# Two modulated layers: gated memory, stick-breaking attention, product-key experts

A Trainium2 kernel in raw Bass, and a series of changes to it. Each change is traced through the code, then its result is given.

The kernel streams weight tiles through a ring of four SBUF slots. The scalar engine rounds each tile into `w_hi`, the vector or GpSimd engine subtracts to get `w_lo`, and the tensor engine multiplies both parts into one of four PSUM banks. Semaphores such as `tile_done`, `split_lo` and `emptied_sem` order the ring, and `link` makes an engine wait for one of its own instructions. Modulation columns are computed beside this: `ada_load(n)` brings row `2 * DC + n` of `ada` into slot `n % 2` of `ada_w` on the scalar queue, and `ada_dot` on the vector engine reduces it into one column of `mod`. A load waits through `ada_used` for the dot that last used its slot, and a dot waits on `ada0` or `ada1` for its load; the biased columns then feed `scol`, `g1p` and the norm shifts.

## The inputs

The reference program's inputs, by name, type and shape:

~~~text
x: float32 [1, 512, 1024]
c: float32 [1, 1024]
l0_ada_w: float32 [1024, 6144]
l0_ada_b: float32 [6144]
l0_norm_mix: float32 [1024]
l0_w_in: float32 [1024, 3592]
l0_b_igate: float32 [4]
l0_b_fgate: float32 [4]
l0_conv_w: float32 [3, 512]
l0_mlstm_norm: float32 [512]
l0_w_out: float32 [1024, 1024]
l0_norm_ffn: float32 [1024]
l0_peer_wq: float32 [1024, 2048]
l0_peer_k1: float32 [128, 128]
l0_peer_k2: float32 [128, 128]
l0_peer_u: float32 [16384, 1024]
l0_peer_v: float32 [16384, 1024]
l1_ada_w: float32 [1024, 6144]
l1_ada_b: float32 [6144]
l1_norm_mix: float32 [1024]
l1_w_qkv: float32 [1024, 3072]
l1_q_norm: float32 [64]
l1_k_norm: float32 [64]
l1_w_out: float32 [1024, 1024]
l1_norm_ffn: float32 [1024]
l1_peer_wq: float32 [1024, 2048]
l1_peer_k1: float32 [128, 128]
l1_peer_k2: float32 [128, 128]
l1_peer_u: float32 [16384, 1024]
l1_peer_v: float32 [16384, 1024]
~~~

## The kernel

This version passes the check below. Parts that the changes do not touch are left out, as marked.

~~~python
from contextlib import ExitStack
import concourse.bass as bass
from concourse import mybir
F32 = mybir.dt.float32
F32R = mybir.dt.float32r
BF16 = mybir.dt.bfloat16
U32 = mybir.dt.uint32
ALU = mybir.AluOpType
ACT = mybir.ActivationFunctionType
AX_X = mybir.AxisListType.X
ds = bass.ds
P = 128
SEQ = 512
D = 1024
DC = D // P
EPS = 1e-6
CH = SEQ // P
HEADS = 4
SB_HEADS = 16
HD = D // SB_HEADS
PH = 8
TOPK = 16
NKEYS = 128
GROUP = 8
NGROUP = NKEYS // GROUP
V_TURNS = (NGROUP - 4) // 2
UNIT = 2
U_EARLY = 30
QUAD = 4
FETCHED = 64
DENSE_T = SEQ - FETCHED
PICKS = PH * TOPK * FETCHED // P
U_ROWS, V_ROWS = 2, 4
QUADS = DENSE_T // QUAD
QUAD_FROM = U_EARLY * DC + 12
LOW_AHEAD = 2
BATCH = 64
NBATCH = DENSE_T // BATCH
BATCH_QUADS = BATCH // QUAD
def quad_step(q):
    return QUAD_FROM + 16 * q // 3
U_GATED = quad_step(QUADS - 1) // DC + 1
FIRST_UNIT_AT = U_GATED + 3
V_FETCH_AT = 2 + PICKS - (NKEYS - U_GATED - 1)
V_FETCH_AT = -(-V_FETCH_AT // GROUP) * GROUP
LOWEST = -3.0e38
MASKED = -1.0e30
HEADS_FROM = 13
ADA_FROM = 6
NO_SIGN = 0x7FFFFFFF
N_IN = 29
N_OUT = DC
N_WQ = 2 * PH
N_DENSE = 2 * NKEYS
N_QKV = 3 * DC
IN0 = 0
OUT0 = IN0 + N_IN
WQ0 = OUT0 + N_OUT
DENSE0 = WQ0 + N_WQ
QKV1 = DENSE0 + N_DENSE
OUT1 = QKV1 + N_QKV
WQ1 = OUT1 + N_OUT
DENSE1 = WQ1 + N_WQ
N_TILES = DENSE1 + N_DENSE
WQ = (WQ0, WQ1)
DENSE = (DENSE0, DENSE1)
OUTP = (OUT0, OUT1)
RING = 4
LEAD = 3
ADA = 6 * DC
def evacuators():
    dense = "a" * NKEYS + "d" * NKEYS
    layer = "d" * N_OUT + "a" * N_WQ + dense
    return "a" * N_IN + layer + "a" * N_QKV + layer
COUNTS = {"scores": N_WQ, "sc": N_WQ, "ranked": N_WQ, "gate_arg": 1, "gate_exp": 1, "ex": 3, "ex_tp": 3,
          "exT": 3, "hot": QUADS, "one": QUADS, "g_mm": QUADS, "g_hi": QUADS, "g_out": QUADS, "stored0": 16 * ((NBATCH + 1) // 2), "stored1": 16 * (NBATCH // 2), "picked": 3, "shift": 1,
          "h_rows": 1, "u_row": 16 * PICKS // U_ROWS, "v_row": 16 * PICKS // V_ROWS, "dotted": PICKS, "z_gel": 1,
          "added": PICKS,
          "gel_stored": 16 * (NKEYS // 4), "unit": 16 * NKEYS // UNIT, "product": NKEYS, "a_hi": NKEYS,
          "acted": NKEYS}
NORMS = ("n0", "f0", "n1", "f1")
NORM_COUNTS = {"sq": DC, "acc": DC, "sum": 1, "var": 1, "std": 1, "diag": 2, "rstd": 1, "y": DC, "hi": DC, "lo": DC}
SHIFT = {"n0": (0, 0), "f0": (0, 3 * DC), "n1": (1, 0), "f1": (1, 3 * DC)}
def counted(layer):
    return {name: n * layer for name, n in COUNTS.items()}
def normed(tag, name):
    return NORMS.index(tag) * NORM_COUNTS[name]
ADA_OUT = (4 * DC, 8 * DC)
ADA_V = 6 * DC
EVAC = evacuators()
assert len(EVAC) == N_TILES
def emptied(kind, t):
    return EVAC[:t + 1].count(kind)
def build(nc, stream, x_t, c, ada, ada_b, gains, gate_b, conv_w, mnorm, keys, qk_norm, u0, v0, u1, v1, out_t):
    ctx = ExitStack()
    base = -(-nc.sbuf_base // 64) * 64
    limit = nc.sbuf_usable_end
    place = [base]
    def sb(name, shape, dt=F32):
        size = mybir.dt.size(dt)
        for n in shape[1:]:
# ... lines 102 to 104 left out
        assert place[0] <= limit, (name, place[0], limit)
        return t
    ident = sb("ident", [P, P])
    identb = sb("identb", [P, P], BF16)
# ... lines 109 to 117 left out
    iota = sb("iota", [P, P])
    mod = sb("mod", [P, 2, ADA])
    adab = sb("adab", [P, 2, ADA])
    gain = sb("gain", [P, 4, DC])
    scol = sb("scol", [P, 4, DC])
    g1p = sb("g1p", [P, 4, DC])
    gateb = sb("gateb", [HEADS, 2])
    convw = sb("convw", [P, HEADS, 3])
# ... lines 126 to 142 left out
    KB = 1024
# ... lines 144 to 243 left out
    g_dram = [nc.dram_tensor(f"g_dram{l}", (NBATCH, P, NKEYS, BATCH), F32, kind="Internal").ap()
              for l in range(2)]
    gel_dram = [nc.dram_tensor(f"gel_dram{l}", (NKEYS, P, DENSE_T), F32, kind="Internal").ap() for l in range(2)]
    bank = [ctx.enter_context(nc.psum_tensor(f"bank{i}", [P, SEQ], F32)) for i in range(RING)]
    gbank = [ctx.enter_context(nc.psum_tensor(f"gbank{i}", [P, QUAD, 2, NKEYS], F32)) for i in range(2)]
    misc = [gbank[i // 2][:, 2 * (i % 2):2 * (i % 2) + 2].rearrange("p t n e -> p (t n e)") for i in range(4)]
    sems = {}
    def S(name):
        if name not in sems:
            sems[name] = ctx.enter_context(nc.semaphore(name))
        return sems[name]
# ... lines 255 to 257 left out
    def wait(eng, sem, value):
        if isinstance(value, int) and value <= 0:
            return
        eng.wait_ge(sem, value)
    def zq(h, j, n):
        b = (bank, misc)[h % 2][min(j, 2)]
        return b[:, 0:P] if j == 3 else b[:, n * P:]
    def obank(h):
        return (bank, misc)[h % 2][3]
# ... lines 267 to 270 left out
        def load(i, s):
            sp_.dma_start(raw[:, s, :], stream[ds(i * RING + s, 1), :, :].rearrange("a p n -> p (a n)")
                          ).then_inc(landed[s], 16)
# ... lines 274 to 288 left out
    def _(pool):
        def link(ins, n=[0]):
            n[0] += 1
            ins.then_inc(S("pool_link"), 1)
            pool.wait_ge(S("pool_link"), n[0])
# ... lines 294 to 316 left out
        def low(t, off=0):
            s = t % RING
            pool.wait_ge(split_hi, t + 1 + off)
            pool.tensor_tensor(w_lo[:, s, :], raw[:, s, :], w_hi[:, s, :].bitcast(F32),
                               ALU.subtract).then_inc(split_lo, 1)
        def lows(first, end):
            wait(pool, split_lo, first)
            rounds = (end - first) // RING
            with pool.Fori(0, rounds) as i:
# ... lines 326 to 350 left out
    def _(act):
        def high(t, off=0):
            if t >= N_TILES:
                return
            s = t % RING
            act.wait_ge(landed[s], 16 * (t // RING + 1) + off * (16 // RING))
            wait(act, tile_done, t - RING + 1 + off)
            act.activation(w_hi[:, s, :], raw[:, s, :], ACT.Copy).then_inc(split_hi, 1)
        def link(ins, n=[0]):
            n[0] += 1
            ins.then_inc(S("act_link"), 1)
            act.wait_ge(S("act_link"), n[0])
        def square(tag, k, x_ready):
            act.wait_ge(*x_ready)
            wait(act, S("norm_acc"), normed(tag, "acc") + k - 1)
            act.activation(sq[:, k % 2, :], xT[:, k, :], ACT.Square).then_inc(S("norm_sq"), 1)
        small_in = [(xT[:], x_t), (cvec[:], c.partition_broadcast(P))]
        act.dma_start(small_in[0][0], small_in[0][1]).then_inc(S("x_landed"), 16)
        act.dma_start(small_in[1][0], small_in[1][1]).then_inc(S("c_landed"), 16)
        def ada_load(n, off=0):
            wait(act, S("ada_used"), n - 1 + off)
            src = ada[ds(2 * DC + n + off, 1), :, :].rearrange("a p n -> p (a n)")
            act.dma_start(ada_w[:, n % 2, :], src).then_inc(S(f"ada{n % 2}"), 16)
# ... lines 374 to 379 left out
        for t in range(RING):
            high(t)
        ada_load(0)
        ada_load(1)
        def norm(tag):
            l, part = SHIFT[tag]
            act.wait_ge(S("norm_var"), normed(tag, "var") + 1)
            act.activation(root_mean[:], root_mean[:], ACT.Sqrt).then_inc(S("norm_std"), 1)
            for k in range(DC):
                act.wait_ge(S("norm_y"), normed(tag, "y") + k + 1)
                act.activation(h_hi[:, k, :], hw[:, k, :], ACT.Identity, bias=mod[:, l, part + k:part + k + 1]
                               ).then_inc(S("norm_hi"), 1)
        norm("n0")
        def row_log():
            act.wait_ge(S("row_abs"), 1)
            act.preload_act_table_set("natural_log_exp_and_others")
            link(act.activation(t1[:], t1[:], ACT.Exp, scale=-1.0))
            act.activation(t1[:], t1[:], ACT.Ln, bias=1.0).then_inc(S("row_ln"), 1)
# ... lines 398 to 423 left out
        for m in range(N_IN):
# ... lines 425 to 427 left out
            if ADA_FROM <= m < ADA_FROM + 15:
                ada_load(2 * (m - ADA_FROM) + 2)
                ada_load(2 * (m - ADA_FROM) + 3)
            act.wait_ge(tile_done, t + 1)
            b = bank[t % RING]
# ... lines 433 to 440 left out
            elif which == 6:
                act.activation(oT[:, k, :], b[:], ACT.Sigmoid).then_inc(e, 1)
            else:
                act.activation((kT, vT, cbT, ccT, chT)[which - 1][:, k, :], b[:], ACT.Copy).then_inc(e, 1)
            if m == 1:
# ... lines 446 to 450 left out
        def mixed(h):
            act.wait_ge(S("mix"), h + 1)
            act.activation(h_hi[:, h, :], qT[:, h, :], ACT.Copy).then_inc(S("mix_hi"), 1)
        high(OUT0 + LEAD)
        for k in range(HEADS):
            act.wait_ge(S("conv"), k + 1)
            act.activation(h_hi[:, HEADS + k, :], chT[:, k, :], ACT.Copy).then_inc(S("conv_hi"), 1)
        for h in range(HEADS - 1):
            mixed(h)
        head_work(HEADS - 1, 3)
        mixed(HEADS - 1)
        def projected_out(layer):
            for m in range(N_OUT):
                t = OUTP[layer] + m
                if m or layer:
                    high(t + LEAD)
                for n in range(2):
                    ada_load(ADA_OUT[layer] + 2 * m + n)
                square(f"f{layer}", m, (emptied_sem["d"], emptied("d", t)))
        def peer(layer):
            past = counted(layer)
            norm(f"f{layer}")
            def scores_out(m):
                act.wait_ge(S("scores"), past["scores"] + m + 1)
                act.activation(sc[:, m, :, :], misc[m % 2][:].rearrange("p (c n) -> p c n", c=CH),
                               ACT.Copy).then_inc(S("sc"), 1)
            for m in range(N_WQ):
                t = WQ[layer] + m
                high(t + LEAD)
                act.wait_ge(tile_done, t + 1)
# ... lines 481 to 499 left out
            for n in range(4):
                u_tile(n)
            first = 24
            with act.Fori(0, (first - 4) // 4) as i:
                for n in range(4, 8):
                    u_tile(n, i * 4)
            for n in range(first, first + 4):
                u_tile(n)
            act.wait_ge(S("gate_arg"), past["gate_arg"] + 1)
            act.activation(ex[:, 2, :, :], ex[:, 2, :, :], ACT.Exp).then_inc(S("gate_exp"), 1)
            for n in range(first + 4, U_EARLY):
                u_tile(n)
            act.wait_ge(S("ex_tp"), past["ex_tp"] + 3)
            for n in range(3):
                act.activation(exT[:, n, :], misc[n][:], ACT.Copy).then_inc(S("exT"), 1)
            def gates_high(q):
                b, o = q // BATCH_QUADS, QUAD * (q % BATCH_QUADS)
                act.wait_ge(S("g_mm"), past["g_mm"] + q + 1)
                if b >= 2 and o == 0:
                    act.wait_ge(S(f"stored{b % 2}"), past[f"stored{b % 2}"] + 16 * (b // 2))
                act.activation(stage[:, b % 2, :, o:o + QUAD], gbank[q % 2][:, :, 0].rearrange("p t e -> p e t"),
                               ACT.Copy).then_inc(S("g_hi"), 1)
            def store_batch(b):
                act.wait_ge(S("g_out"), past["g_out"] + BATCH_QUADS * (b + 1))
                act.dma_start(g_dram[layer][b].rearrange("p e t -> p (e t)"),
                              stage[:, b % 2, :, :].rearrange("p e t -> p (e t)")).then_inc(S(f"stored{b % 2}"), 16)
            def load_unit(u, off=0):
                if not isinstance(off, int) or u >= 2:
                    act.wait_ge(S("acted"), past["acted"] + UNIT * (u - 1) + off * UNIT)
                b = u % 2
                act.dma_start(gates[:, b, :, :, :], g_dram[layer].rearrange("b p e t -> p b e t")[
                    :, :, ds(u * UNIT + off * UNIT, UNIT), :]).then_inc(S(f"unit{b}"), 16)
                act.dma_start(gin[:, b, :, :], gel_dram[layer].rearrange("e p t -> p e t")[
                    :, ds(u * UNIT + off * UNIT, UNIT), :]).then_inc(S(f"unit{b}"), 16)
            def a_high(n, off=0):
                x = gin[:, n // UNIT % 2, n % UNIT, :]
                act.wait_ge(S("product"), past["product"] + n + 1 + off)
                act.activation(a_hi[:, n // GROUP % 2, n % GROUP, :], x, ACT.Copy).then_inc(S("a_hi"), 1)
# ... lines 538 to 545 left out
                    for s in range(4):
                        act.wait_ge(stored[s], past["gel_stored"] + 16 * (2 * GROUP // 4))
                    for u in range(2):
                        load_unit(u)
                j = n - FIRST_UNIT_AT - 1
                if 0 <= j < GROUP // UNIT:
                    if j:
                        load_unit(j + 1)
                    for m in range(UNIT * j, UNIT * j + UNIT):
                        a_high(m)
            for s in range(4):
                act.wait_ge(stored[s], past["gel_stored"] + 16 * (NKEYS // 4))
            def v_tiles(g, i=0, turn=0):
                for k in range(GROUP):
                    high(t0 + NKEYS + g * GROUP + k + LEAD, i * 16 if turn else 0)
                    u = ((g + 1) * GROUP + k) // UNIT + 1
                    if k % UNIT == 0 and (turn or u < NKEYS // UNIT):
                        load_unit(u, i * (2 * GROUP // UNIT) if turn else 0)
                    if turn or g < NGROUP - 1:
                        a_high((g + 1) * GROUP + k, i * 16 if turn else 0)
                    if layer == 0 and k == 0:
                        ada_load(ADA_V + g)
                    if layer == 0 and not turn and g == NGROUP - 1:
                        square("n1", k, (emptied_sem["d"], emptied("d", t0 + NKEYS + g * GROUP + k)))
            for g in range(NGROUP):
                if g * GROUP == V_FETCH_AT:
                    act.wait_ge(S("dotted"), past["dotted"] + PICKS)
                    act.activation(z[:], z[:], ACT.Gelu).then_inc(S("z_gel"), 1)
                v_tiles(g)
        projected_out(0)
        peer(0)
        norm("n1")
        def root(m):
            act.wait_ge(S("qk_var"), m + 1)
            act.activation(qrs[:], qrs[:], ACT.Sqrt).then_inc(S("qk_std"), 1)
        def v_out(k):
            act.wait_ge(S("av_tp"), k + 1)
            act.activation(av[:, :, k * P:(k + 1) * P], misc[k % 2][:].rearrange("p (c n) -> p c n", c=CH),
                           ACT.Copy).then_inc(S("av_out"), 1)
        for m in range(N_QKV):
            t = QKV1 + m
            high(t + LEAD)
            act.wait_ge(tile_done, t + 1)
            if m < 2 * DC:
                wait(act, S("qk_done"), m - 1)
                act.activation(qsq[:, m % 2, :], bank[t % RING][:], ACT.Square)
                act.activation(qf[:, m % 2, :], bank[t % RING][:], ACT.Copy
                               ).then_inc(emptied_sem["a"], 1)
            else:
                if m < 2 * DC + 2:
                    act.wait_ge(S("qk_done"), m - 1)
                wait(act, S("av_tp"), m - 2 * DC - 1)
                act.activation(qf[:, m % 2, :], bank[t % RING][:], ACT.Copy
                               ).then_inc(emptied_sem["a"], 1)
            if 1 <= m <= 2 * DC:
# ... lines 601 to 607 left out
        def sticks(h):
            for j in range(CH):
                act.wait_ge(S("z_abs"), CH * h + j + 1)
                zs = sp[:, h % 2, j, j * P:]
                act.activation(zs, zs, ACT.Exp, scale=-1.0).then_inc(S("z_exp"), 1)
                act.wait_ge(S("z_exp"), CH * h + j + 1)
                act.activation(zs, zs, ACT.Ln, bias=1.0).then_inc(S("z_ln"), 1)
# ... lines 615 to 620 left out
        def weights(h):
            for j in range(CH):
                act.wait_ge(S("logw"), CH * h + together[j])
                wait(act, S("att_out"), h)
                act.activation(att[:, j, j * P:], zq(h, j, j), ACT.Exp).then_inc(S("att"), 1)
        def mixed(h):
            o = HD * (h % 2)
            act.wait_ge(S("att_out"), h + 1)
            act.activation(h_hi[o:o + HD, h // 2, :], obank(h)[o:o + HD, :], ACT.Copy
                           ).then_inc(S("o_hi"), 1)
# ... lines 631 to 647 left out
    def _(pe):
        def tile(t, hi, lo, off=0, ready=None, width=SEQ, more=None):
            b = bank[t % RING]
            pe.wait_ge(split_lo, t + 1 + off)
# ... lines 652 to 666 left out
        def h_tile(t, **kw):
            tile(t, lambda k: h_hi[:, k, :], lambda k: h_lo[:, k, :], **kw)
        def u_tile(t, **kw):
            tile(t, lambda k: h_hi[:, k, 0:DENSE_T], lambda k: h_lo[:, k, 0:DENSE_T], width=DENSE_T, **kw)
        def norm(tag):
            pe.wait_ge(S("norm_acc"), normed(tag, "acc") + DC)
            for k in range(CH):
                last = pe.matmul(misc[0][:, k:k + 1], acc[:, k * P:(k + 1) * P], mean[:], start=True, stop=True)
            last.then_inc(S("norm_sum"), 1)
            for n in range(2):
                pe.wait_ge(S("norm_diag"), normed(tag, "diag") + n + 1)
                last = pe.matmul(misc[1][:], ones_r[:], diag[:, n].rearrange("p c t -> p (c t)"), start=(n == 0),
                                 stop=(n == 1))
            last.then_inc(S("norm_rstd"), 1)
        def begin(t):
            pe.wait_ge(split_lo, t + 1)
            if t >= RING:
                pe.wait_ge(emptied_sem[EVAC[t - RING]], emptied(EVAC[t - RING], t - RING))
        def highs(t, k, first):
            w = slice(k * P, (k + 1) * P)
            pe.matmul(bank[t % RING][:], w_hi[:, t % RING, w], h_hi[:, k, :], start=first, stop=False)
            pe.matmul(bank[t % RING][:], w_lo[:, t % RING, w], h_hi[:, k, :], start=False, stop=False)
        def lows(t, k, last):
            mm = pe.matmul(bank[t % RING][:], w_hi[:, t % RING, k * P:(k + 1) * P], h_lo[:, k, :], start=False,
                           stop=last)
            if last:
                mm.then_inc(tile_done, 1)
# ... lines 694 to 797 left out
        def mixed_high(k):
            if k < HEADS:
                pe.wait_ge(S("mix_hi"), k + 1)
            else:
                pe.wait_ge(S("conv_hi"), k - HEADS + 1)
        def mixed_low(k):
            if k < HEADS:
                pe.wait_ge(S("mix_lo"), k + 1)
            else:
                pe.wait_ge(S("conv_lo"), k - HEADS + 1)
# ... lines 808 to 810 left out
        def peer(layer):
# ... lines 812 to 868 left out
            def gate_quads(n):
                def before(k):
                    if n * DC + k in quad_at:
                        gate_quad(quad_at[n * DC + k])
                return before
# ... lines 874 to 877 left out
            def add_fetched(k):
# ... lines 879 to 883 left out
                return more
            def v_tiles(g, i=0, turn=0):
                pe.wait_ge(S("acted"), past["acted"] + GROUP * (g + 1) + (i * 16 if turn else 0))
                last = not turn and g == NGROUP - 1
                if last:
                    pe.wait_ge(S("added"), past["added"] + PICKS)
                for k in range(GROUP):
                    tile(t0 + NKEYS + g * GROUP + k, lambda b: a_hi[:, g % 2, b, :],
                         lambda b: a_lo[:, g % 2, b, :], off=i * 16 if turn else 0, width=DENSE_T,
                         more=add_fetched(k) if last else None)
            v_tiles(0)
            with pe.Fori(0, V_TURNS) as i:
                for half in range(2):
                    v_tiles(1 + half, i, 1)
            for g in range(1 + 2 * V_TURNS, NGROUP):
                v_tiles(g)
        peer(0)
        norm("n1")
        def square_sums(m):
            pe.wait_ge(emptied_sem["a"], emptied("a", QKV1 + m))
            wait(pe, S("qk_var"), m - 1)
            pe.matmul(misc[2 + m % 2][:], halfones[:], qsq[:, m % 2, :], start=True, stop=True
                      ).then_inc(S("qk_ss"), 1)
# ... lines 907 to 926 left out
        def logits(h):
            o, m = HD * (h % 2), h // 2
            for j in range(CH):
                if 2 <= h and j < 3:
                    pe.wait_ge(S("att"), CH * (h - 2) + together[j])
                pe.matmul(zq(h, j, j), ak[o:o + HD, m, j * P:(j + 1) * P], aq[o:o + HD, m, j * P:],
# ... lines 933 to 935 left out
                if j != 2:
                    last.then_inc(S("z"), 2 if j == 3 else 1)
        def log_weights(h):
            pe.wait_ge(S("sp_hi"), CH * (h + 1))
            pe.wait_ge(S("sp_lo"), CH * (h + 1))
            for j in range(CH):
# ... lines 942 to 947 left out
                if j != 2:
                    last.then_inc(S("logw"), 2 if j == 3 else 1)
        def weighted(h):
            o = HD * (h % 2)
# ... lines 952 to 967 left out
        pe.wait_ge(S("o_lo"), SB_HEADS)
        for m in range(N_OUT):
            h_tile(OUT1 + m)
        peer(1)
    @block.vector
    def _(dve):
        links = [0]
        def link(ins):
            links[0] += 1
            ins.then_inc(S("dve_link"), 1)
            dve.wait_ge(S("dve_link"), links[0])
        def ada_dot(n, dst, off=0):
            s = n % 2
            dve.wait_ge(S(f"ada{s}"), 16 * (n // 2 + 1) + (off * 8))
            dve.tensor_tensor_reduce(ada_w[:, s, :], ada_w[:, s, :], cvec[:], 1.0, 0.0, ALU.mult, ALU.add,
                                     dst).then_inc(S("ada_used"), 1)
        def mod_dot(n):
            ada_dot(n, mod[:, 1, n - 4 * DC:n - 4 * DC + 1])
        def biased(first, end):
            return dve.tensor_tensor(mod[:, 1, first:end], mod[:, 1, first:end], adab[:, 1, first:end], ALU.add)
        def columns(n, l, part):
            return dve.scalar_tensor_tensor(out=scol[:, n, :], in0=mod[:, l, part + DC:part + 2 * DC], scalar=1.0,
                                     in1=gain[:, n, :], op0=ALU.add, op1=ALU.mult)
        def add_square(tag, k):
            dve.wait_ge(S("norm_sq"), normed(tag, "sq") + k + 1)
            if k == 0:
                dve.tensor_copy(acc[:], sq[:, 0, :]).then_inc(S("norm_acc"), 1)
            else:
                dve.wait_ge(S("norm_acc"), normed(tag, "acc") + k)
                dve.tensor_tensor(acc[:], acc[:], sq[:, k % 2, :], ALU.add).then_inc(S("norm_acc"), 1)
        def root(tag):
            dve.wait_ge(S("norm_sum"), normed(tag, "sum") + 1)
            dve.tensor_scalar(root_mean[:], misc[0][:, 0:CH], EPS, None, ALU.add).then_inc(S("norm_var"), 1)
            dve.wait_ge(S("norm_std"), normed(tag, "std") + 1)
            link(dve.reciprocal(root_mean[:], root_mean[:]))
            wide = [P, CH, P]
            spread = (ident[:].unsqueeze(1).to_broadcast(wide), root_mean[:].unsqueeze(2).to_broadcast(wide))
            dve.tensor_tensor(diag[:, 0], *spread, ALU.mult).then_inc(S("norm_diag"), 1)
            link(dve.tensor_tensor(acc[:].rearrange("p (c t) -> p c t", c=CH), *spread, ALU.mult))
            dve.wait_ge(S("norm_diag"), normed(tag, "diag") + 1)
            dve.tensor_tensor(diag[:, 1], acc[:].rearrange("p (c t) -> p c t", c=CH), diag[:, 0].bitcast(F32),
                              ALU.subtract).then_inc(S("norm_diag"), 1)
            dve.wait_ge(S("norm_rstd"), normed(tag, "rstd") + 1)
        def norm(tag, n):
            l, part = SHIFT[tag]
            for k in range(DC):
                dve.scalar_tensor_tensor(out=hw[:, k, :], in0=xT[:, k, :], scalar=scol[:, n, k:k + 1], in1=misc[1][:],
                                         op0=ALU.mult, op1=ALU.mult).then_inc(S("norm_y"), 1)
            for k in range(DC):
                dve.wait_ge(S("norm_y"), normed(tag, "y") + k + 1)
                dve.wait_ge(S("norm_hi"), normed(tag, "hi") + k + 1)
                dve.scalar_tensor_tensor(out=h_lo[:, k, :], in0=hw[:, k, :], scalar=mod[:, l, part + k:part + k + 1],
                                         in1=h_hi[:, k, :].bitcast(F32), op0=ALU.add, op1=ALU.subtract
                                         ).then_inc(S("norm_lo"), 1)
        def x_update(t, m, n, off=0, width=SEQ):
            dve.wait_ge(tile_done, t + 1 + off)
            if emptied("d", t) > DC:
                dve.wait_ge(emptied_sem["d"], emptied("d", t) - DC + off)
            x = xT[:, m, 0:width]
            dve.scalar_tensor_tensor(out=x, in0=bank[t % RING][:, 0:width], scalar=g1p[:, n, m:m + 1],
                                     in1=x, op0=ALU.mult, op1=ALU.add
                                     ).then_inc(emptied_sem["d"], 1)
# ... lines 1030 to 1032 left out
        dve.wait_ge(S("small_landed"), 16 * 7)
        link(dve.tensor_scalar(qkn[:, 0:1], qkn[:, 0:1], float(HD) ** -0.5, None, ALU.mult))
        root("n0")
        def first_low(k):
            dve.wait_ge(S("norm_hi"), normed("n0", "hi") + k + 1)
            dve.scalar_tensor_tensor(out=h_lo[:, k, :], in0=hw[:, k, :], scalar=mod[:, 0, k:k + 1],
                                     in1=h_hi[:, k, :].bitcast(F32), op0=ALU.add, op1=ALU.subtract
                                     ).then_inc(S("norm_lo"), 1)
        for k in range(DC):
            dve.wait_ge(S(f"ada_first{k}"), 16)
            for n in range(2):
                last = dve.tensor_tensor_reduce(ada_first[:, k, n, :], ada_first[:, k, n, :], cvec[:], 1.0, 0.0,
                                                ALU.mult, ALU.add, mod[:, 0, n * DC + k:n * DC + k + 1])
            link(last)
            dve.tensor_tensor(mod[:, 0, k:k + 1], mod[:, 0, k:k + 1], adab[:, 0, k:k + 1], ALU.add)
            link(dve.tensor_tensor(mod[:, 0, DC + k:DC + k + 1], mod[:, 0, DC + k:DC + k + 1],
                                   adab[:, 0, DC + k:DC + k + 1], ALU.add))
            link(dve.scalar_tensor_tensor(out=scol[:, 0, k:k + 1], in0=mod[:, 0, DC + k:DC + k + 1], scalar=1.0,
                                          in1=gain[:, 0, k:k + 1], op0=ALU.add, op1=ALU.mult))
            dve.scalar_tensor_tensor(out=hw[:, k, :], in0=xT[:, k, :], scalar=scol[:, 0, k:k + 1], in1=misc[1][:],
                                     op0=ALU.mult, op1=ALU.mult).then_inc(S("norm_y"), 1)
            if k:
                first_low(k - 1)
        first_low(DC - 1)
        dve.wait_ge(emptied_sem["a"], 1)
        dve.tensor_scalar(li[:], li[:], gateb[:, 0:1], None, ALU.add)
        link(dve.tensor_scalar(lf[:], lf[:], gateb[:, 1:2], None, ALU.add))
        dve.tensor_scalar(t1[:].bitcast(U32), lf[:].bitcast(U32), NO_SIGN, None, ALU.bitwise_and
                          ).then_inc(S("row_abs"), 1)
        H = P // 2
# ... lines 1063 to 1069 left out
        def scan(buf, op):
            for n in range(7):
                a, b, w = n % 2, (n + 1) % 2, 1 << n
                link(dve.tensor_tensor(buf[:, b, :, H:], buf[:, a, :, H:], buf[:, a, :, H - w:H + P - w], op))
# ... lines 1074 to 1087 left out
        dve.tensor_tensor(emrow[:], mrow[:], bsum, ALU.add).then_inc(S("row_m"), 1)
        def first_ada(n):
            ada_dot(n, mod[:, 0, 2 * DC + n:2 * DC + n + 1])
        for n in range(4):
# ... lines 1092 to 1104 left out
        def by_chunk(ap):
            return ap.rearrange("p (c n) -> p c n", c=CH)
        def head_work(h, step):
            w0, w1, w2, hm = pt[:], qw[:, h, :], den_w[:, h, :], qT[:, h, :]
            if step == 0:
                dve.wait_ge(S("k_tp"), h + 1)
                for k in range(CH - 1):
                    last = dve.tensor_scalar(k_nat[:, k, :], misc[2][:, k * P:(k + 1) * P],
                                             gcols[:, 1, k, h:h + 1], None, ALU.mult)
                last.then_inc(S("kw"), 1)
                dve.wait_ge(S("m_mm"), h + 1)
                link(dve.tensor_tensor(by_chunk(w0), by_chunk(misc[0][:]),
                                       gcols[:, 0, :, h:h + 1].to_broadcast([P, CH, P]), ALU.subtract))
                dve.tensor_scalar(w0, w0, 0.0, None, ALU.max).then_inc(S("d_arg"), 1)
                dve.wait_ge(S("d_exp"), h + 1)
                dve.wait_ge(S("qk_mm"), h + 1)
# ... lines 1121 to 1123 left out
            elif step == 1:
# ... lines 1125 to 1128 left out
                for k in range(1, CH - 1):
                    src = misc[3][:, 2 * P:] if k == 1 else misc[0][:, 0:2 * P]
                    last = dve.scalar_tensor_tensor(out=state[:, k, :], in0=state[:, k - 1, :],
                                                    scalar=decay_b[:, h, k:k + 1], in1=src, op0=ALU.mult,
# ... lines 1133 to 1136 left out
            elif step == 2:
# ... lines 1138 to 1142 left out
                dve.tensor_tensor(hm, misc[2][:], w2, ALU.mult).then_inc(S("hm"), 1)
            else:
                dve.wait_ge(S("hm"), h + 1)
                dve.wait_ge(S("hm_ss"), h + 1)
# ... lines 1147 to 1157 left out
        def mix(h):
            dve.wait_ge(emptied_sem["a"], N_IN - HEADS + h + 1)
            dve.scalar_tensor_tensor(out=qT[:, h, :], in0=qT[:, h, :], scalar=mnormc[:, h:h + 1],
                                     in1=oT[:, h, :], op0=ALU.mult, op1=ALU.mult).then_inc(S("mix"), 1)
        def mix_low(h):
            dve.wait_ge(S("mix"), h + 1)
            dve.wait_ge(S("mix_hi"), h + 1)
            dve.tensor_tensor(h_lo[:, h, :], qT[:, h, :], h_hi[:, h, :].bitcast(F32), ALU.subtract
                              ).then_inc(S("mix_lo"), 1)
        def convolve(k):
            dve.wait_ge(emptied_sem["a"], 22 + k)
            u, y = ccT[:, k, :], chT[:, k, :]
            link(dve.tensor_tensor(u, ccT[:, k, :], chT[:, k, :], ALU.mult))
            link(dve.tensor_scalar(y, u, convw[:, k, 2:3], None, ALU.mult))
            for n in (1, 2):
                link(dve.scalar_tensor_tensor(out=chT[:, k, n:], in0=ccT[:, k, 0:SEQ - n],
# ... lines 1174 to 1176 left out
        for m in range(11, N_IN):
            if m < ADA_FROM + 16:
                for n in (2 * (m - ADA_FROM), 2 * (m - ADA_FROM) + 1):
                    first_ada(n)
            if N_IN - HEADS < m:
                mix(m - N_IN + HEADS - 1)
# ... lines 1183 to 1186 left out
        mix(HEADS - 1)
        mix_low(HEADS - 1)
        dve.wait_ge(S("ada_used"), 4 * DC)
        link(dve.tensor_tensor(mod[:, 0, 2 * DC:], mod[:, 0, 2 * DC:], adab[:, 0, 2 * DC:], ALU.add))
        columns(1, 0, 3 * DC)
        dve.tensor_scalar(g1p[:, 0, :], mod[:, 0, 2 * DC:3 * DC], 1.0, None, ALU.add)
        link(dve.tensor_scalar(g1p[:, 1, :], mod[:, 0, 5 * DC:6 * DC], 1.0, None, ALU.add))
        def output(layer):
            for m in range(N_OUT):
                x_update(OUTP[layer] + m, m, 2 * layer)
                if m:
                    add_square(f"f{layer}", m - 1)
                if layer and m == 5:
                    link(biased(4 * DC, 5 * DC))
                    columns(3, 1, 3 * DC)
                if m < N_OUT - 1:
                    for n in range(2):
                        mod_dot(ADA_OUT[layer] + 2 * m + n)
            add_square(f"f{layer}", N_OUT - 1)
            root(f"f{layer}")
        def peer(layer):
            past = counted(layer)
            norm(f"f{layer}", 2 * layer + 1)
            for n in range(2 * N_OUT - 2, 2 * N_OUT):
                mod_dot(ADA_OUT[layer] + n)
            if layer:
                dve.wait_ge(S("ada_used"), 10 * DC)
                link(biased(5 * DC, 6 * DC))
                dve.tensor_scalar(g1p[:, 3, :], mod[:, 1, 5 * DC:6 * DC], 1.0, None, ALU.add)
            def step(instructions):
                for ins in instructions:
                    last = ins()
                link(last)
            def top16(values, spare, v, i):
                r = range(CH)
                step([lambda c=c: dve.max(v(c)[:, 0:8], values(c)) for c in r])
                step([lambda c=c: dve.max_index(i(c)[:, 0:8], v(c)[:, 0:8], values(c)) for c in r] +
                     [lambda c=c: dve.match_replace(spare(c), v(c)[:, 0:8], values(c), LOWEST) for c in r])
                step([lambda c=c: dve.max(v(c)[:, 8:16], spare(c)) for c in r])
                return [lambda c=c: dve.max_index(i(c)[:, 8:16], v(c)[:, 8:16], spare(c)) for c in r]
            def rank(m):
                h, half = m // 2, m % 2
# ... lines 1229 to 1245 left out
            dve.tensor_tensor(ex[:, 2, :, :, :], topv[:], topv[:, :, :, 0:1].to_broadcast([P, CH, PH, TOPK]),
                              ALU.subtract).then_inc(S("gate_arg"), 1)
            dve.tensor_scalar(pos[:, 0], topi[:], 4, None, ALU.logical_shift_right)
            link(dve.tensor_scalar(pos[:, 1], topi[:], TOPK - 1, None, ALU.bitwise_and))
            dve.tensor_copy(posf[:], pos[:])
            link(dve.tensor_copy(i16f[:], i16[:]))
# ... lines 1252 to 1281 left out
            dve.wait_ge(S("exT"), past["exT"] + 3)
            link(dve.tensor_copy(part, exT[:, 2, :]))
            link(dve.tensor_tensor(exT[:, 3, :], exT[:, 2, :], part.bitcast(F32), ALU.subtract))
            link(dve.tensor_copy(exT[:, 2, :], part.bitcast(F32)))
            def low(t, off=0):
                s = t % RING
                dve.wait_ge(split_hi, t + 1 + off)
                dve.tensor_tensor(w_lo[:, s, :], raw[:, s, :], w_hi[:, s, :].bitcast(F32),
                                  ALU.subtract).then_inc(split_lo, 1)
# ... lines 1291 to 1313 left out
            for n in range(U_EARLY, U_GATED):
                low(DENSE[layer] + n + LOW_AHEAD)
                while q < QUADS and quad_step(q) < (n + 1) * DC:
                    if q + 2 < QUADS:
                        one_hots(q + 2)
# ... lines 1319 to 1327 left out
            def add_row(j):
                if j == 0:
                    dve.wait_ge(S("z_gel"), past["z_gel"] + 1)
                    link(dve.tensor_tensor(share[:], share[:], z[:], ALU.mult))
                row = v_rows[:, j % V_ROWS, :]
                dve.wait_ge(S(f"v_row{j % V_ROWS}"), past["v_row"] + 16 * (j // V_ROWS + 1))
                if j == 0:
                    add = dve.tensor_scalar(fetched[:], row, share[:, 0:1], None, ALU.mult)
                else:
                    dve.wait_ge(S("added"), past["added"] + j)
                    add = dve.scalar_tensor_tensor(out=fetched[:], in0=row, scalar=share[:, j:j + 1], in1=fetched[:],
                                                   op0=ALU.mult, op1=ALU.add)
                add.then_inc(S("added"), 1)
# ... lines 1341 to 1347 left out
                                  gates[:, u % 2, :, j, :], ALU.mult).then_inc(S("product"), 1)
            def a_low(n, off=0):
                hi, lo = a_hi[:, n // GROUP % 2, n % GROUP, :], a_lo[:, n // GROUP % 2, n % GROUP, :]
                dve.wait_ge(S("a_hi"), past["a_hi"] + n + 1 + off)
                dve.tensor_tensor(lo, gin[:, n // UNIT % 2, n % UNIT, :], hi.bitcast(F32), ALU.subtract
                                  ).then_inc(S("acted"), 1)
            def fetched_row(tile):
                if tile < PICKS:
                    dot(tile)
                add = tile - (NKEYS - U_GATED - 1) - V_FETCH_AT
                if 0 <= add < PICKS:
                    add_row(add)
            def v_tiles(g):
                for k in range(GROUP):
                    n, v = (g + 1) * GROUP + k, g * GROUP + k
                    if v + LOW_AHEAD < NKEYS:
                        low(DENSE[layer] + NKEYS + v + LOW_AHEAD)
                    if n < NKEYS:
                        product(n)
                    fetched_row(NKEYS - U_GATED - 1 + v)
                    if n < NKEYS:
                        a_low(n)
                    x_update(DENSE[layer] + NKEYS + v, k, 2 * layer + 1, width=SEQ if g == NGROUP - 1 else DENSE_T)
                    if layer == 0 and g == NGROUP - 1 and k:
                        add_square("n1", k - 1)
                    if layer == 0 and k == 1:
                        mod_dot(ADA_V + g)
            for n in range(U_GATED, NKEYS):
                low(DENSE[layer] + n + LOW_AHEAD)
                if n > U_GATED:
                    fetched_row(n - U_GATED - 1)
                m = UNIT * (n - FIRST_UNIT_AT - 1)
                if 0 <= m < GROUP:
                    for j in range(UNIT):
                        product(m + j)
                    for j in range(UNIT):
                        a_low(m + j)
            for g in range(NGROUP):
                v_tiles(g)
        output(0)
        peer(0)
        add_square("n1", DC - 1)
        root("n1")
        link(biased(0, 2 * DC))
        link(columns(2, 1, 0))
        norm("n1", 2)
        for m in range(2 * DC):
            dve.wait_ge(S("qk_ss"), m + 1)
            dve.tensor_scalar(qrs[:], misc[2 + m % 2][:], 1.0 / HD, EPS, ALU.mult, ALU.add
                              ).then_inc(S("qk_var"), 1)
            dve.wait_ge(S("qk_std"), m + 1)
            link(dve.reciprocal(qrs[:], qrs[:]))
            which, k = divmod(m, DC)
            dve.scalar_tensor_tensor(out=(aq, ak)[which][:, k, :], in0=qf[:, m % 2, :],
                                     scalar=qkn[:, which:which + 1], in1=qrs[:], op0=ALU.mult, op1=ALU.mult
                                     ).then_inc(S("qk_done"), 1)
            dve.wait_ge(S("qk_done"), m + 1)
        dve.wait_ge(S("ada_used"), ADA_OUT[1])
        link(biased(2 * DC, 4 * DC))
        dve.tensor_scalar(g1p[:, 2, :], mod[:, 1, 2 * DC:3 * DC], 1.0, None, ALU.add)
        def sticks(h):
            if h >= 2:
                dve.wait_ge(S("sp_lo"), CH * (h - 1))
            for j in range(CH):
                dve.wait_ge(S("z"), CH * h + together[j])
                dve.tensor_scalar(sp[:, h % 2, j, j * P:].bitcast(U32), zq(h, j, j).bitcast(U32),
                                  NO_SIGN, None, ALU.bitwise_and).then_inc(S("z_abs"), 1)
            for j in range(CH):
                dve.wait_ge(S("z_ln"), CH * h + j + 1)
                dve.scalar_tensor_tensor(out=sp[:, h % 2, j, j * P:], in0=zq(h, j, j), scalar=0.0,
                                         in1=sp[:, h % 2, j, j * P:], op0=ALU.max, op1=ALU.add
                                         ).then_inc(S("sp"), 1)
        def stick_lows(h):
# ... lines 1421 to 1442 left out
def kernel(**inputs):
# ... lines 1444 to 1447 left out
    def tiles(w):
        return w.reshape(DC, P, -1, P).transpose(2, 1, 0, 3).reshape(-1, P, D)
    def expert_tiles(u, v):
        ut = u.reshape(P, NKEYS, DC, P).transpose(1, 3, 2, 0).reshape(NGROUP, GROUP, P, D)
        vt = v.reshape(P, NGROUP, GROUP, DC, P).transpose(1, 3, 0, 2, 4).reshape(NGROUP, DC, P, D)
        return [ut.reshape(-1, P, D), vt.reshape(-1, P, D)]
    def col(v, n=D):
        return v.reshape(n // P, P).T
    w_in = a["l0_w_in"]
    W = HEADS * P
# ... lines 1458 to 1481 left out
    args = [nc.dram_tensor(k + "_dram", v.shape, F32, kind="ExternalInput").ap() for k, v in data.items()]
    out_t = nc.dram_tensor("out_dram", (P, DC, SEQ), F32, kind="ExternalOutput").ap()
    build(nc, *args, out_t)
    r = run(nc, [{k + "_dram": v for k, v in data.items()}], core_ids=[0])
    return r.results[0]["out_dram"].transpose(2, 1, 0).reshape(1, SEQ, D)
~~~

## The check

Each version is built for the chip and then run in the instruction-level simulator with its race detector on. The run must end, and the outputs must be finite and agree with the reference within bounds. A version can fail by a data race (a PSUM bank conflict among them), a semaphore race, a deadlock, NaN or inf, wrong values, a read of memory that it has not written, or a refusal by the build. The simulator fills memory that was never written with NaN and refuses most reads of bytes that still belong to an earlier tile.

## Change 1, to the kernel above

~~~diff
--- before.py
+++ after.py
@@ -85,8 +85,6 @@
     return {name: n * layer for name, n in COUNTS.items()}
 def normed(tag, name):
     return NORMS.index(tag) * NORM_COUNTS[name]
-ADA_OUT = (4 * DC, 8 * DC)
-ADA_V = 6 * DC
 EVAC = evacuators()
 assert len(EVAC) == N_TILES
 def emptied(kind, t):
@@ -464,8 +462,6 @@
                 t = OUTP[layer] + m
                 if m or layer:
                     high(t + LEAD)
-                for n in range(2):
-                    ada_load(ADA_OUT[layer] + 2 * m + n)
                 square(f"f{layer}", m, (emptied_sem["d"], emptied("d", t)))
         def peer(layer):
             past = counted(layer)
@@ -564,7 +560,7 @@
                     if turn or g < NGROUP - 1:
                         a_high((g + 1) * GROUP + k, i * 16 if turn else 0)
                     if layer == 0 and k == 0:
-                        ada_load(ADA_V + g)
+                        ada_load(4 * DC + g)
                     if layer == 0 and not turn and g == NGROUP - 1:
                         square("n1", k, (emptied_sem["d"], emptied("d", t0 + NKEYS + g * GROUP + k)))
             for g in range(NGROUP):
@@ -585,6 +581,9 @@
         for m in range(N_QKV):
             t = QKV1 + m
             high(t + LEAD)
+            if m < 2 * DC:
+                ada_load(4 * DC + NGROUP + 2 * m)
+                ada_load(4 * DC + NGROUP + 2 * m + 1)
             act.wait_ge(tile_done, t + 1)
             if m < 2 * DC:
                 wait(act, S("qk_done"), m - 1)
@@ -981,10 +980,6 @@
             dve.wait_ge(S(f"ada{s}"), 16 * (n // 2 + 1) + (off * 8))
             dve.tensor_tensor_reduce(ada_w[:, s, :], ada_w[:, s, :], cvec[:], 1.0, 0.0, ALU.mult, ALU.add,
                                      dst).then_inc(S("ada_used"), 1)
-        def mod_dot(n):
-            ada_dot(n, mod[:, 1, n - 4 * DC:n - 4 * DC + 1])
-        def biased(first, end):
-            return dve.tensor_tensor(mod[:, 1, first:end], mod[:, 1, first:end], adab[:, 1, first:end], ALU.add)
         def columns(n, l, part):
             return dve.scalar_tensor_tensor(out=scol[:, n, :], in0=mod[:, l, part + DC:part + 2 * DC], scalar=1.0,
                                      in1=gain[:, n, :], op0=ALU.add, op1=ALU.mult)
@@ -1196,23 +1191,11 @@
                 x_update(OUTP[layer] + m, m, 2 * layer)
                 if m:
                     add_square(f"f{layer}", m - 1)
-                if layer and m == 5:
-                    link(biased(4 * DC, 5 * DC))
-                    columns(3, 1, 3 * DC)
-                if m < N_OUT - 1:
-                    for n in range(2):
-                        mod_dot(ADA_OUT[layer] + 2 * m + n)
             add_square(f"f{layer}", N_OUT - 1)
             root(f"f{layer}")
         def peer(layer):
             past = counted(layer)
             norm(f"f{layer}", 2 * layer + 1)
-            for n in range(2 * N_OUT - 2, 2 * N_OUT):
-                mod_dot(ADA_OUT[layer] + n)
-            if layer:
-                dve.wait_ge(S("ada_used"), 10 * DC)
-                link(biased(5 * DC, 6 * DC))
-                dve.tensor_scalar(g1p[:, 3, :], mod[:, 1, 5 * DC:6 * DC], 1.0, None, ALU.add)
             def step(instructions):
                 for ins in instructions:
                     last = ins()
@@ -1371,7 +1354,7 @@
                     if layer == 0 and g == NGROUP - 1 and k:
                         add_square("n1", k - 1)
                     if layer == 0 and k == 1:
-                        mod_dot(ADA_V + g)
+                        ada_dot(4 * DC + g, mod[:, 1, g:g + 1])
             for n in range(U_GATED, NKEYS):
                 low(DENSE[layer] + n + LOW_AHEAD)
                 if n > U_GATED:
@@ -1388,10 +1371,13 @@
         peer(0)
         add_square("n1", DC - 1)
         root("n1")
-        link(biased(0, 2 * DC))
+        dve.wait_ge(S("ada_used"), 4 * DC + NGROUP)
+        link(dve.tensor_tensor(mod[:, 1, 0:2 * DC], mod[:, 1, 0:2 * DC], adab[:, 1, 0:2 * DC], ALU.add))
         link(columns(2, 1, 0))
         norm("n1", 2)
         for m in range(2 * DC):
+            for n in (2 * m, 2 * m + 1):
+                ada_dot(4 * DC + NGROUP + n, mod[:, 1, 2 * DC + n:2 * DC + n + 1])
             dve.wait_ge(S("qk_ss"), m + 1)
             dve.tensor_scalar(qrs[:], misc[2 + m % 2][:], 1.0 / HD, EPS, ALU.mult, ALU.add
                               ).then_inc(S("qk_var"), 1)
@@ -1402,9 +1388,11 @@
                                      scalar=qkn[:, which:which + 1], in1=qrs[:], op0=ALU.mult, op1=ALU.mult
                                      ).then_inc(S("qk_done"), 1)
             dve.wait_ge(S("qk_done"), m + 1)
-        dve.wait_ge(S("ada_used"), ADA_OUT[1])
-        link(biased(2 * DC, 4 * DC))
+        dve.wait_ge(S("ada_used"), 10 * DC)
+        link(dve.tensor_tensor(mod[:, 1, 2 * DC:], mod[:, 1, 2 * DC:], adab[:, 1, 2 * DC:], ALU.add))
+        columns(3, 1, 3 * DC)
         dve.tensor_scalar(g1p[:, 2, :], mod[:, 1, 2 * DC:3 * DC], 1.0, None, ALU.add)
+        link(dve.tensor_scalar(g1p[:, 3, :], mod[:, 1, 5 * DC:6 * DC], 1.0, None, ALU.add))
         def sticks(h):
             if h >= 2:
                 dve.wait_ge(S("sp_lo"), CH * (h - 1))
~~~

Layer 1's modulation loads and dots move out of the output projections into the layer 0 V tiles and the QKV loop, and the bias, `scol` and `g1p` steps move with them. Two things are to be checked: whether `ada_load` and `ada_dot` take the same indices in the same order without a circular wait through `ada_used`, and whether each `mod[:, 1]` column is complete before its first reader.

The V tiles load 32 + g, and QKV trip m loads 48 + 2m and 49 + 2m, up to 79. The dots take the same indices in the same order. Load n awaits `ada_used` at n - 1, so dot n - 2. Dot n awaits 16 * (n // 2 + 1), and load n is number n // 2 + 1 in its slot. In the V tiles load 32 + g needs dot 30 + g, from g = 2 on the dot two groups back. From m = 1 on, trip m's loads need the dots that head vector trip m - 1, after `qk_done` reaches m - 1. The passing kernel's `wait(act, S("qk_done"), m - 1)` in trip m is met with only `high(t + LEAD)` done in that trip, and `high` still precedes the loads. No circle arises.

Dots 32 to 47 fill columns 0 to 15, and `4 * DC + NGROUP` = 48 is awaited before the linked bias and the linked `columns(2, 1, 0)`, so `norm("n1", 2)` reads finished data. Dots 48 to 79 fill columns 16 to 47; `10 * DC` = 80 is awaited before their linked bias. The closing `link` on `g1p[:, 3, :]` stands behind `columns(3, 1, 3 * DC)` and `g1p[:, 2, :]` in VectorE's strict FIFO, ahead of the layer 1 output readers.

Verdict: it passes the check.

Result: the version passed the check.

## Change 2, to the kernel above

~~~diff
--- before.py
+++ after.py
@@ -585,6 +585,9 @@
         for m in range(N_QKV):
             t = QKV1 + m
             high(t + LEAD)
+            if m < 2 * DC:
+                ada_load(4 * DC + NGROUP + 2 * m)
+                ada_load(4 * DC + NGROUP + 2 * m + 1)
             act.wait_ge(tile_done, t + 1)
             if m < 2 * DC:
                 wait(act, S("qk_done"), m - 1)
~~~

Two `ada_load` calls per tile are added to the scalar engine's loop over the first `2 * DC` QKV tiles, and the vector engine is unchanged. Two things are to be checked: whether `ada_used` can reach the count that each added load awaits at that point, and whether the `ada0` and `ada1` counts still tell each later `mod_dot` that its own row is in `ada_w`.

On entering the QKV loop `ada_used` can reach 64: 32 layer 0 dots, 16 from the output projection and 16 from the V tiles. Added load 48 + 2m awaits 47 + 2m, so trips 0 to 8 find their counts met without any new dot. Load 48 in trip 0 goes into `ada_w[:, 0, :]` and raises `ada0` from 512 to 528. Load 50 in trip 1 goes into the same slot and awaits `ada_used` of 49, already passed. It does not depend on `ada0` reaching 528. The Trainium skill, "DMA: Bandwidth & Descriptors", says that a later DMA on the same ring may finish its write before an earlier one. The two writes of slot 0 are a data race.

Load 66 in trip 9 awaits 65. Dot 64 belongs to `output(1)`, while the vector loop still needs the scalar engine's tile 9, so that trip would hang. The counts are spoiled too: `mod_dot(64)` awaits 528, which load 48 supplies. Both lie after trip 1, where the unordered writes are met.

Verdict: it fails with a data race.

Result: the version failed with a data race.

~~~text
RaceCondition: Single-core race (core 0)
WRITE(ada_w_74) without proper synchronization with prior op WRITE(ada_w_74) that updates ada0 to 528, but this WRITE only waited on ada0 >= 512. Both are SDMA packets (numbered per (queue, engine) ring, over the whole run, in the order their producers registered them): prior is packets on HWDGE queue of Activation (qActDynamicHW) engines 0,1,2,3,4,5,6,7,8,9,10,11,12,13,14,15 (#329 on engine 0); current is packets on HWDGE queue of Activation (qActDynamicHW) engines 0,1,2,3,4,5,6,7,8,9,10,11,12,13,14,15 (#331 on engine 0): same ring (engine 0), but no packet from #329 up to (not including) #33 [cut]
[cut]
~~~

## Change 3, on top of change 1

~~~diff
--- before.py
+++ after.py
@@ -1373,7 +1373,7 @@
         root("n1")
         dve.wait_ge(S("ada_used"), 4 * DC + NGROUP)
         link(dve.tensor_tensor(mod[:, 1, 0:2 * DC], mod[:, 1, 0:2 * DC], adab[:, 1, 0:2 * DC], ALU.add))
-        link(columns(2, 1, 0))
+        columns(2, 1, 0)
         norm("n1", 2)
         for m in range(2 * DC):
             for n in (2 * m, 2 * m + 1):
~~~

The `link` around `columns(2, 1, 0)` is removed, so `norm("n1", 2)` follows that instruction directly on the vector engine. Two things are to be checked: whether the write of `scol[:, 2, :]` is complete before the first `scalar_tensor_tensor` of `norm` reads its scalar from it, and whether the biased `mod[:, 1, 0:2 * DC]` is complete before `columns` reads it.

`columns(2, 1, 0)` is a `scalar_tensor_tensor` that writes `scol[:, 2, :]` and carries no semaphore increment once `link` is gone. The next vector instruction is the k = 0 `scalar_tensor_tensor` of `norm("n1", 2)`, with `scalar=scol[:, n, k:k + 1]`, n = 2. The head of `norm` only unpacks `SHIFT[tag]`, so neither a wait nor another vector instruction stands between write and read. The last wait before the read is the `link` of the bias, one instruction too early to cover `columns`. The read of `scol` races with the write.

A chip is not safe either. The Trainium skill, "VectorE: DVE Perf Modes", reports that a `tensor_reduce` statistic used as the next vector instruction's per-partition scalar is read stale, and that the pipeline drain is not a data-visibility fence.

The other place is ordered. `dve.wait_ge(S("ada_used"), 4 * DC + NGROUP)` covers dots 32 to 47 for columns 0 to 15, and `link` around the bias `tensor_tensor` makes the engine wait for it before `columns` reads `mod[:, 1, 8:16]`.

Verdict: it fails with a data race.

Result: the version failed with a data race.

~~~text
RaceCondition: Single-core race (core 0)
READ(scol_64) without proper synchronization with prior op WRITE(scol_64) which is DVE instruction #2044, but this READ is only synchronized with DVE instructions through #2043.
Prior Instruction I-24394 : DVE TensorScalarPtr wait:S[dve_link]>=227 out=[dt.float32@scol_64_set+16:[[32, 128], [1, 8]]] in=[dt.float32@mod_61_set+56:[[96, 128], [1, 8]], 1, dt.float32@gain_63_set+16:[[32, 128], [1, 8]]] op0=AluOpType.add reverse0=False op1=AluOpType.mult reverse1=False apply_transpose=False is_tensor_scalar_addr=False is_scalar_tensor_tensor=True is_tensor_tensor_scan=False negate_second_output=False 
[cut]
~~~
